# A change to a kernel

A Trainium2 kernel in Tile. Each change is traced through the code before it is run; then its result is given, and at the end why.

## The inputs

From the reference program:

~~~python
D_MODEL = 1024
BATCH = 1
SEQ = 256
DEPTH = 2
GRID_W = 64
CTX_LEN = 256
N_MIXERS = 2
N_EVEN = (DEPTH + 1) // 2
N_ODD = DEPTH // 2
CHUNK = 128
A_WIDTH = D_MODEL
A_GROUPS = 16
A_GROUP_CH = A_WIDTH // A_GROUPS
HEAD_DIM = 64
N_Q_HEADS = D_MODEL // HEAD_DIM
N_KV_HEADS = 4
Q_PER_KV = N_Q_HEADS // N_KV_HEADS
QKV_WIDTH = (N_Q_HEADS + 2 * N_KV_HEADS) * HEAD_DIM
WINDOW = 128
BLOCK = 128
ROPE_BASE = 10000.0
D_FF = (7 * D_MODEL) // 2
N_EXPERTS = 8
TOP_K = 2
EPS = 1e-6
NEG_INF = -1e30
kernel_name = 'hybrid_chunkmlp_swa_moe_dit'
_first_inputs = setup_inputs
_narrow_inputs = setup_inputs
~~~

The reference program's inputs, by name, type and shape:

~~~text
x: float32 [1, 256, 1024]
c: float32 [1, 1024]
ctx: float32 [1, 256, 1024]
c_ctx: float32 [1024]
ada_w: float32 [2, 1024, 6144]
ada_b: float32 [2, 6144]
norm_g: float32 [2, 2, 1024]
final_g: float32 [1024]
a_w_in: float32 [1, 1024, 2048]
a_v_g: float32 [1, 1024]
a_v_b: float32 [1, 1024]
a_w_s: float32 [1, 16, 128, 128]
a_b_s: float32 [1, 16, 128]
a_w_out: float32 [1, 1024, 1024]
b_w_qkv: float32 [1, 1024, 1536]
b_sink: float32 [1, 16]
b_w_out: float32 [1, 1024, 1024]
ffn_w_gate: float32 [1, 1024, 3584]
ffn_w_up: float32 [1, 1024, 3584]
ffn_w_down: float32 [1, 3584, 1024]
moe_w_router: float32 [1, 1024, 8]
moe_w_gate: float32 [1, 8, 1024, 3584]
moe_w_up: float32 [1, 8, 1024, 3584]
moe_w_down: float32 [1, 8, 3584, 1024]
~~~

## The kernel

This version passes the check below. Parts that the changes do not touch are left out, as marked.

~~~python
import numpy as np
import concourse.bass as bass
import concourse.tile as tile
from concourse import mybir
import concourse._compat as _compat
def _quiet(msg, *args, **kwargs):
    pass
_compat.warn_once_per_call_stack = _quiet
_compat.log.warn_once_per_call_stack = _quiet
F32 = mybir.dt.float32
F32R = mybir.dt.float32r
I32 = mybir.dt.int32
# ... lines 13 to 15 left out
PSUM = bass.MemoryType.PSUM
P = 128
D = 1024
DT = D // P
# ... lines 20 to 25 left out
NE = 8
# ... lines 27 to 70 left out
PARTS = {"S": (64, 1), "M": (32, 3)}
SLOTCAP = [P if m == "L" else PARTS[m][0] * PARTS[m][1] for m in MODES]
# ... lines 73 to 75 left out
def constants():
# ... lines 77 to 79 left out
    def add(name, a):
        nonlocal off
        a = np.asarray(a, np.float32).reshape(P, -1)
        CST[name] = (off, off + a.shape[1])
        off += a.shape[1]
# ... lines 85 to 92 left out
    for m, (n, k) in PARTS.items():
# ... lines 94 to 114 left out
def body(tc, nc, I, out, dbg=None):
# ... lines 116 to 118 left out
    V, A, PE = nc.vector, nc.scalar, nc.tensor
    from contextlib import ExitStack
    top = ExitStack()
    with top:
        con = top.enter_context(pool(name="con", bufs=1))
# ... lines 124 to 129 left out
        def s2t(dt=F32):
            return ph.tile([P, 512], dt, name="s2", bufs=S2)
        def wtile():
            return ph.tile([P, UNIT], F32R, name="w", bufs=4)
        def wpair():
            return [wtile() for _ in range(2)]
        def mm_ps(dt=F32):
            return psp.tile([P, 512], dt, name="mm", bufs=6)
        def tp_ps(dt=F32):
            return psp.tile([P, 512], dt, name="tp", bufs=2)
        def split(hi, lo, src):
            A.copy(hi, src)
            V.tensor_sub(lo, src, hi)
        def load_unit(src, shape):
            return fill(wst.tile([P, UNIT], F32, name="wst", bufs=3), src, shape)
        def view(t, shape):
            return t[:, :shape[0] * shape[1]].rearrange("p (a b) -> p a b", b=shape[1])
        def fill(t, src, shape):
            v = view(t, shape)
            cur["dma"] = nc.sync.dma_start(v, src).ins
            return v
        def weights(src, shape, load, pair, pieces):
            v = load(src, shape)
            hi, lo = (view(t, shape) for t in pair())
            size = shape[0] * shape[1] // pieces
            m = size // shape[1]
            for a in range(0, shape[0], max(m, 1)):
                w = min(shape[1], size)
                for b in range(0, shape[1], w):
# ... lines 159 to 172 left out
        class Stream:
# ... lines 174 to 178 left out
            def prepare(self, pair):
                src, shape, *pieces = self.units.pop(0)
                self.ready.append(weights(src, shape, self.how[0], pair, pieces[0] if pieces else self.pieces))
# ... lines 182 to 189 left out
        def by_rows(W, r0, k, c0, n):
            return W[r0:r0 + k * P, c0:c0 + n].rearrange("(k p) n -> p k n", p=P), (k, n)
# ... lines 192 to 204 left out
        cst = con.tile([P, SHORT], F32, name="cst")
        cst2 = hp.tile([P, CONST.shape[1] - SHORT], F32, name="cst2")
# ... lines 207 to 213 left out
        cc = s2t()[0:32, :P]
# ... lines 215 to 218 left out
        vec = s2t()[:, :P]
        nc.sync.dma_start(vec[0:96, :], I["ada_b"].rearrange("l (k p) -> (l k) p", p=P))
        nc.sync.dma_start(vec[96:128, :], I["norm_g"].rearrange("l n (k p) -> (l n k) p", p=P))
        sinkb = con.tile([P, NQ], F32, name="sinkb")
        fgrow = con.tile([DT, P], F32, name="fgrow")
        nsink = con.tile([P, NQ], F32, name="nsink")
        maskr = hp.tile([P, 2, P], F32R, name="maskr")
        wr = con.tile([P, DT, NE], F32, name="wr")
        def later_inputs():
            with tc.issue_after(cur["dma"]):
                nc.sync.dma_start(wr, I["moe_w_router"][0].rearrange("(k p) e -> p k e", p=P))
                nc.sync.dma_start(cst2, I["consts"][:, SHORT:])
                nc.sync.dma_start(sinkb, I["b_sink"].to_broadcast([P, NQ]))
# ... lines 232 to 240 left out
        epst = con.tile([P, 2], F32, name="epst")
# ... lines 242 to 246 left out
        A.activation(epst[:, 1:2], epst[:, 0:1], AF.Silu)
        warm = s2t()
        V.memset(warm, 0.0)
        wp = mm_ps()
# ... lines 251 to 256 left out
        cs = s2t()[0:32, :P]
# ... lines 258 to 263 left out
        def conditions():
            A.activation(cs[0:16, :], cc[0:16, :], AF.Silu)
            pt = tp_ps()
            PE.transpose(pt[:, 0:16], cs[0:16, :], ident[0:16, 0:16])
            V.tensor_copy(cT32[:, :, 0:2], pt[:, 0:16].rearrange("p (s k) -> p k s", s=2))
        def vectors():
            pt = tp_ps()
            PE.transpose(pt[:, 0:P], vec, ident)
            V.tensor_copy(vecT, pt[:, 0:P])
        def biases():
            pt = tp_ps()
            PE.transpose(pt[:, 0:32], cc, ident[0:32, 0:32])
            V.tensor_copy(bsT, pt[:, 0:32])
        def tokens_transposed(c):
            for h in range(2):
                pt = mm_ps() if h else tp_ps()
# ... lines 280 to 283 left out
                if c >= 2:
                    A.copy(dst, src)
                else:
                    cur["tt"] = V.tensor_copy(dst, src).ins
        firsts = [t[:, i * UNIT:(i + 1) * UNIT] for t in (bp.tile([P, SLOT], F32, name="b16", bufs=NB) for _ in range(2))
                  for i in range(2)][:NFIRST]
        def dense_load(src, shape):
            return fill(firsts.pop(0), src, shape) if firsts else load_unit(src, shape)
        vv = slot(F32, "p (t c) -> p t c", t=4)
        rB0 = hp.tile([P, T], F32, name="rb", bufs=1)
        r0 = con.tile([P, 3, 4], F32, name="r0")
        half = con.tile([P, 4], F32, name="half")
        V.memset(half, -0.5)
        def rpow(out_, in_):
            nc.gpsimd.tensor_tensor(out_, in_, half[:, :in_.shape[-1]], op=OP.pow)
        def squares(c):
            A.activation(vv[:, c, :], xtok[c], AF.Square, accum_out=r0[:, 0, c:c + 1])
        def first_scale(i):
            cs_ = slice(2 * i, 2 * i + 2)
            V.tensor_scalar(r0[:, 1, cs_], r0[:, 0, cs_], 1.0 / D, EPS, op0=OP.mult, op1=OP.add)
            rpow(r0[:, 2, cs_], r0[:, 1, cs_])
            dg = s2t()
# ... lines 306 to 308 left out
            pr = mm_ps()
# ... lines 310 to 317 left out
        identr = con.tile([P, P], F32R, name="identr")
        V.tensor_copy(identr, ident)
        modT = [con.tile([P, 48, 2], F32, name=f"modT{l}") for l in range(2)]
        G = [[con.tile([P, DT, 2], F32, name=f"G{l}{n}") for n in range(2)] for l in range(2)]
        g2row = con.tile([P, D], F32, name="g2row")
        def diagonals(column, m):
            dg = s2t()
# ... lines 325 to 327 left out
        def ada_first():
            sv = I["ada_w"][0].rearrange("(k p) (m d c) -> p k m d c", p=P, m=6, d=DT)
            for d in range(DT):
# ... lines 331 to 334 left out
                ps = mm_ps()
# ... lines 336 to 339 left out
                ev = s2t()
                V.tensor_copy(ev[:, :256], ps[:, :256])
                yield
                pt = tp_ps()
# ... lines 344 to 351 left out
                yield d
        def ada(l, cg):
            ps = mm_ps()
            for k in range(DT):
                u = load_unit(I["ada_w"][l, k * P:(k + 1) * P, cg * UNIT:(cg + 1) * UNIT].unsqueeze(1), (1, UNIT))
# ... lines 357 to 359 left out
                if k < DT - 1:
                    yield
            ev = s2t()
            V.tensor_copy(ev, ps)
            pt = tp_ps()
# ... lines 365 to 376 left out
            yield
        def ada_sum(l, pairs):
# ... lines 379 to 384 left out
            def finish(ps, b0):
                ev = s2t()
                V.tensor_copy(ev, ps)
                pt = tp_ps()
# ... lines 389 to 405 left out
            for pair in pairs:
                for w in range(2):
                    acc_ = [s2t() for _ in range(2)]
                    for kh in range(2):
# ... lines 410 to 417 left out
                        yield
                        n += 1
                        ready(n)
                    def sums(pair=pair, w=w, acc_=acc_):
                        if w == 0:
                            waiting[pair] = mm_ps()
# ... lines 424 to 426 left out
                    todo.append((n + ADA - 1, sums))
# ... lines 428 to 440 left out
        HS = (slice(0, 256), slice(256, 512))
        def stat(d, h):
            if d == 0:
                if h not in nst:
                    t = s2t()
                    nst.update({i: [t[:, HS[i]]] for i in range(2)})
                A.activation(nst[h][0], hT(0, h), AF.Square)
                return
            sq = s2t()[:, :256]
            A.activation(sq, hT(d, h), AF.Square)
# ... lines 451 to 454 left out
        def rtok(h):
            ps = mm_ps()
# ... lines 457 to 461 left out
            r = con.tile([P, 2, 2], F32, name="rn", bufs=2)
            V.tensor_scalar(r[:, 0, :], ps[:, 0:2], 1.0 / D, EPS, op0=OP.mult, op1=OP.add)
            rpow(r[:, 1, :], r[:, 0, :])
            return r[:, 1, :]
        def rnorm(h, r):
            dg = s2t()
            for c in range(2):
                cur["dg"] = V.tensor_scalar(dg[:, c * P:(c + 1) * P], ident, r[:, c:c + 1], None, op0=OP.mult).ins
            pr = mm_ps()
# ... lines 471 to 474 left out
        def modulated(l, n, d, h, rb):
            tmp = s2t()
            V.tensor_mul(tmp[:, :256], hT(d, h), rb)
            hn = s2t()[:, :256]
            A.activation(hn, tmp[:, :256], AF.Identity, bias=mod(l, 3 * n, d, h), scale=G[l][n][:, d, h:h + 1])
            return hn
        def hn_tiles():
            return [slot(F32R, "p (d t) -> p d t", d=DT) for _ in range(2)]
# ... lines 483 to 487 left out
        def project(hi, lo, evict, nfeed=0, look=1):
            ps = {}
            def mm(t, k):
                if k == 0:
                    ps[t] = mm_ps()
                ts = slice(t * P, (t + 1) * P)
# ... lines 494 to 502 left out
        def project_heads(hi, lo, toks, evict, after_k=None):
            u = stream.take()
            ps = {}
            def mm(t, k):
                if k == 0:
                    ps[t] = mm_ps()
                ts = slice(t * P, (t + 1) * P)
# ... lines 510 to 527 left out
        plan = [by_rows(Win, 512 * kh, 4, c0, 512) for c0 in (1024, 1536, 0, 512) for kh in range(2)]
# ... lines 529 to 534 left out
        plan += [by_rows(Wq, 0, 8, c0, 256) for c0 in (0, 256, 1024, 1280, 512, 768)]
# ... lines 536 to 547 left out
        vs_hi, vs_lo = (slot(F32R, "p (t c) -> p t c", t=4) for _ in range(2))
        ut = side_slot(F32, "p (t c) -> p t c", t=4)
        first = ada_first()
        def first_norm(d, h):
            t = s2t()
            tmp, hn = t[:, :256], t[:, 256:]
            V.tensor_mul(tmp, hT(d, h), rB0[:, HS[h]])
            A.activation(hn, tmp, AF.Identity, bias=mod(0, 0, d, h), scale=G[0][0][:, d, h:h + 1])
            split(hn_hi[:, d, HS[h]], hn_lo[:, d, HS[h]], hn)
        def first_project(evict):
# ... lines 558 to 560 left out
            def products(k, h):
                for t in (2 * h, 2 * h + 1):
                    if k == 0:
                        ps[t] = mm_ps()
                    ts = slice(t * P, (t + 1) * P)
# ... lines 566 to 578 left out
        def gelu_v(h):
            def f(t, ps):
                A.activation(vv[:, t, 512 * h:512 * h + 512], ps, AF.Gelu_apprx_tanh)
            return f
        def gelu_u(h):
            def f(t, ps):
                A.activation(ut[:, t, 512 * h:512 * h + 512], ps, AF.Gelu_apprx_tanh)
# ... lines 586 to 592 left out
        vgb, vbb = vgv[:, 0:D], vgv[:, D:2 * D]
        nc.sync.dma_start(vgb, I["a_v_g"].to_broadcast([P, D]))
        nc.sync.dma_start(vbb, I["a_v_b"].to_broadcast([P, D]))
        mv = con.tile([P, 4, 4], F32, name="bmv")
        for t in range(4):
            stt = con.tile([P, 2, 6], F32, name="bst", bufs=2)
# ... lines 599 to 612 left out
        for b in range(4):
            pt = tp_ps()
# ... lines 615 to 617 left out
        def spatial(d):
            ps = mm_ps().rearrange("p (g n c) -> p g n c", g=2, n=4)
            for g2 in range(2):
                g = 2 * d + g2
                cs_ = slice(64 * g, 64 * g + 64)
# ... lines 623 to 627 left out
        def gated(d):
            pt = tp_ps()
# ... lines 630 to 642 left out
        def out_proj(a, l, i, both, hooks, nfeed=0, each=None):
            full = slice(0, T) if both else HS[0]
            hs = (0, 1) if both else (0,)
            def mm(ps, u, d, k, sl):
                ds_ = slice((d % 2) * P, (d % 2) * P + P)
# ... lines 648 to 655 left out
            for b in range(2):
                u = stream.take(ahead_)
                feed(nfeed)
                ps = [mm_ps() for _ in range(2)]
# ... lines 660 to 662 left out
                for d2 in range(2):
                    for h in hs:
                        done(ps[d2], 2 * b + d2, h)
            u = []
            ps = [mm_ps() for _ in range(4)]
            for h in hs:
                for d in range(4, DT):
# ... lines 670 to 678 left out
                    if h == hs[-1] and d - 4 in hooks:
# ... lines 680 to 700 left out
        def ffn_down(a, hooks):
            u = []
            for run in (((0,), (1,)) if hooks else ((0, 1),)):
                sl = slice(HS[run[0]].start, HS[run[-1]].stop)
                for d in range(DT):
# ... lines 706 to 709 left out
                    with behind("dg"):
                        wh, wl = u[d // 4]
                        ps = mm_ps()
                        ds_ = slice(d % 4 * P, d % 4 * P + P)
# ... lines 714 to 724 left out
        for g in range(7):
            a = slot(F32R, "p (i f t) -> p i f t", i=2, f=4)
            sg = {}
            def gate_up_mm(ps, u, f, k, sl):
                fs = slice(f * P, f * P + P)
                mm3(ps[:, sl], u[0][:, k, fs], u[1][:, k, fs], hn_hi[:, k, sl], hn_lo[:, k, sl], k == 0, k == DT - 1)
            def evict(which, f, ps):
                if which == "g":
                    sg[f] = s2t()
                    A.activation(sg[f], ps, AF.Silu)
# ... lines 735 to 737 left out
            for which in ("g", "u"):
                if g == 0 and which == "g":
                    u = []
                    ps = []
                    for fh in range(2):
                        u.append(stream.take(TK[fh]))
                        ps += [mm_ps() for _ in range(2)]
# ... lines 745 to 758 left out
                for fh in range(2):
                    u = stream.take(2)
                    feed(FEED.get((g, which, fh), 1))
                    for f2 in range(2):
                        ps = mm_ps()
                        for k in range(DT):
                            gate_up_mm(ps, u, f2, k, slice(0, T))
# ... lines 766 to 770 left out
        vt = g2row.rearrange("p (t c) -> p t c", t=4)
# ... lines 772 to 778 left out
        def rope(ps, c, nh):
            w = nh * 64
            t1 = s2t()
            t2 = s2t()
            co = C("cos")[:, c * 64:c * 64 + 64]
            si = C("sin")[:, c * 64:c * 64 + 64]
            V.tensor_mul(t1[:, :w].rearrange("p (h e) -> p h e", e=64), ps[:, :w].rearrange("p (h e) -> p h e", e=64),
                         co.unsqueeze(1).to_broadcast([P, nh, 64]))
# ... lines 787 to 789 left out
            for b in range(2):
                for a in range(2):
                    V.tensor_mul(tv[:, :, a, b, :], pv[:, :, a, 1 - b, :],
                                 sv[:, a, b, :].unsqueeze(1).to_broadcast([P, nh, 16]))
            V.tensor_add(t1[:, :w], t1[:, :w], t2[:, :w])
            return t1[:, :w]
        def k_evict(t, ps):
            k = rope(ps, t, NKV) if t < 2 else ps[:, 0:256]
            kk = k.rearrange("p (h e) -> p h e", e=64)
            ks = [s2t(F32R).rearrange("p (h a e) -> p h a e", h=NKV, a=2) for _ in range(2)]
            A.copy(ks[0][:, :, 0, :], kk)
            A.copy(ks[0][:, :, 1, :], kk)
            for i in range(2):
                V.tensor_sub(ks[1][:, :, i, :], kk, ks[0][:, :, 0, :])
            for i in range(2):
                pt = tp_ps(F32R)
# ... lines 806 to 810 left out
                else:
                    A.copy(kT[:, i, :, t * P:(t + 1) * P], src)
        def v_evict(t, ps):
            A.copy(vt[:, t, :], ps[:, :256])
        def q_evict(kvh):
            def f(t, ps):
                q = rope(ps, t, 4).rearrange("p (h e) -> p h e", e=64)
                qs = s2t(F32R).rearrange("p (h a e) -> p h a e", h=4, a=2)
                A.copy(qs[:, :, 0, :], q)
                V.tensor_sub(qs[:, :, 1, :], q, qs[:, :, 0, :])
                pt = tp_ps(F32R)
                for h in range(4):
                    PE.transpose(pt[:, h * P:h * P + P], qs[:, h, :, :].rearrange("p a e -> p (a e)"), identr)
                A.copy(qT[kvh][:, :, t * P:(t + 1) * P], pt.bitcast(F32).rearrange("p (h t) -> p h t", h=4))
            return f
        def scores(b, g):
            kvh, qc = batches[b]
            if g == 0:
# ... lines 829 to 831 left out
                else:
                    pp[b] = [s2t() for h4 in range(4)]
            p_ = pp[b][2 * g:2 * g + 2]
            mx = con.tile([P, 6, 2], F32, name="mx", bufs=6)
            sc = {}
            for i in range(2):
                ps = mm_ps()
# ... lines 839 to 842 left out
                ks_ = slice((1 - qc) * P, (2 - qc) * P)
                PE.matmul(ps[:, ks_], identr, maskr[:, qc, :], start=False, stop=True)
                V.tensor_reduce(mx[:, 0, i:i + 1], ps, axis=AX.X, op=OP.max, negate=True)
            hs = slice(4 * kvh + 2 * g, 4 * kvh + 2 * g + 2)
            V.scalar_tensor_tensor(mx[:, 2, :], mx[:, 0, :], 0.125, nsink[:, hs], op0=OP.mult, op1=OP.min)
            V.tensor_add(mx[:, 3, :], sinkb[:, hs], mx[:, 2, :])
            for i in range(2):
                A.activation(p_[i], sc[i], AF.Exp, bias=mx[:, 2, i:i + 1], scale=0.125,
                             accum_out=mx[:, 4, i:i + 1])
            A.activation(mx[:, 3, :], mx[:, 3, :], AF.Exp)
            V.tensor_add(mx[:, 4, :], mx[:, 4, :], mx[:, 3, :])
            V.reciprocal(mx[:, 5, :], mx[:, 4, :])
            for i in range(2):
# ... lines 856 to 858 left out
                elif h4 in SCACT:
                    A.activation(p_[i], p_[i], AF.Copy, scale=mx[:, 5, i:i + 1])
                else:
                    V.tensor_scalar(p_[i], p_[i], mx[:, 5, i:i + 1], None, op0=OP.mult)
        def transposed(b, h4):
            pt = mm_ps() if h4 in TMM else tp_ps()
            for kc in range(4):
                PE.transpose(pt[:, kc * P:kc * P + P], pp[b][h4][:, kc * P:kc * P + P], ident)
            pr, par = divmod(h4, 2)
            dst = pTs[:, b % 2, :, par, pr, :]
            src = pt.rearrange("p (k q) -> p k q", k=4)
            if h4 in TACT:
                A.copy(dst, src)
            else:
                V.tensor_copy(dst, src)
        def values(b):
            kvh, qc = batches[b]
            pT = pTs[:, b % 2]
            ps = mm_ps()
# ... lines 878 to 881 left out
            qs_ = slice(qc * P, (qc + 1) * P)
            split(oT[:, 0, 2 * kvh:2 * kvh + 2, qs_], oT[:, 1, 2 * kvh:2 * kvh + 2, qs_],
# ... lines 884 to 894 left out
        def query_products(i):
# ... lines 896 to 899 left out
            ts = slice(t * P, (t + 1) * P)
            later[i] = mm_ps()
# ... lines 902 to 917 left out
        class Expert:
            def __init__(self, mode, col, arrays, e=None):
                self.mode, self.col, self.arrays, self.e = mode, col, arrays, e
                self.ya = None
            def slice(self, which, r0, k, c0, n, long=False):
                W = I["moe_w_" + which][0]
                rows_ = "(p k)" if long else "(k p)"
                if self.e is not None:
                    return W[self.e][r0:r0 + k * P, c0:c0 + n].rearrange(f"{rows_} n -> p k n", p=P)
                w = W[bass.ds(slot_expert(self.col), 1), r0:r0 + k * P, c0:c0 + n]
                if long:
                    return w.rearrange("e (p k) n -> (e p) k n", p=P)
                return w.rearrange("e (k p) n -> p (e k) n", p=P)
            def long(self, w):
                return self.mode != "M" or w == 1024
# ... lines 933 to 938 left out
        def expert_units(exs):
            last = None
            for ex in exs:
                c0 = 0
                for w in CH:
                    k = 2 * 1024 // w
                    for which in ("gate", "up"):
                        for r0 in range(0, D, k * P):
                            yield ex, (which, r0, k, c0, w), (k, w)
                    if last is not None:
                        yield from down_units(*last)
                    last = ex, c0, w
                    c0 += w
            yield from down_units(*last)
        def down_units(ex, c0, w):
            for r0 in range(c0, c0 + w, 2 * P):
                yield ex, ("down", r0, 2, 0, D, ex.long(w)), (2, D)
        SIZES = {"xgb": 2 * UNIT, "sg": UNIT // 2}
        def fill_halves(tiles, src, shape):
            k, n = shape
            return [fill(t, src[:, k // 2 * i:k // 2 * (i + 1)], (k // 2, n)) for i, t in enumerate(tiles)]
        def in_halves(v):
            k = v.shape[1] // 2
# ... lines 962 to 969 left out
        def source(u):
            ex, what, shape = u
            return ex.slice(*what), shape
# ... lines 973 to 977 left out
        def stages():
            i = len(loaded)
            split_ends = max((j for j, u in enumerate(units) if u[0].mode == "L"), default=0)
            while True:
                for n in CYCLE:
                    if n == "wd" and (i <= split_ends or "rest" in cur):
                        continue
                    if i < LEAVE.get(n, i + 1):
                        i += 1
                        yield n
# ... lines 988 to 994 left out
        def stage_load(n, u, behind_):
            src, shape = source(u)
            with tc.issue_after(last_early) if behind_ else ExitStack():
                if n == "hx":
                    return fill_halves(early["hx"], src, shape)
                if n in early:
                    return in_halves(fill(early[n], src, shape))
                p = {"wst": wst, "wst3": cur.get("wst3"), "wd": mp}[n]
                return in_halves(fill(p.tile([P, UNIT], F32, name=n, bufs=BUFS[n]), src, shape))
        class Halves:
# ... lines 1005 to 1008 left out
            def half(self):
                if self.raw is None:
                    u = self.units.pop(0)
                    self.raw = [moe_load(u), u[2], u[0].mode]
                v, (k, n), mode = self.raw
# ... lines 1014 to 1016 left out
                if mode != "L":
# ... lines 1018 to 1022 left out
                size = k // 2 * n
                hi, lo = (t[:, j * size:(j + 1) * size].rearrange("p (a b) -> p a b", b=n) for j in range(2))
# ... lines 1025 to 1029 left out
            def take(self):
                self.ahead(2)
                r = [self.ready.pop(0) for _ in range(2)]
                self.ahead(LH)
                return r
        def raw_row(u, k):
            m = u[0].shape[1]
            return u[k // m][:, k % m, :]
        def row(u, k):
            m = u[0][0].shape[1]
# ... lines 1040 to 1042 left out
        wrg = con.tile([P, DT, NE], F32, name="wrg")
        wrb = con.tile([P, 2, NE], F32, name="wrb")
        ws = s2t()[:, :DT * NE].rearrange("p (k e) -> p k e", k=DT)
        V.tensor_mul(ws, wr, modT[1][:, 24:32, 0:1].to_broadcast([P, DT, NE]))
        V.tensor_mul(wrg, wr, G[1][1][:, :, 0:1].to_broadcast([P, DT, NE]))
        V.tensor_reduce(wrb[:, 0, :], ws.rearrange("p k e -> p e k"), axis=AX.X, op=OP.add)
        pb = mm_ps()
        PE.matmul(pb[:, :NE], ones, wrb[:, 0, :], start=True, stop=True)
        V.tensor_copy(wrb[:, 1, :], pb[:, :NE])
        lgp = mm_ps()
        acct = {(c, h): s2t() for c in range(2) for h in range(2)}
        def acc(c, h):
            return sums[:, c, 512 * h:512 * h + 512]
        def token_major(h):
            for c in range(2):
                pt = tp_ps()
                for d in range(4):
                    PE.transpose(pt[:, d * P:d * P + P], hT(4 * h + d, 0)[:, c * P:(c + 1) * P], ident)
                A.copy(acct[c, h], pt)
# ... lines 1062 to 1071 left out
        def keep_warm(n):
            ps = mm_ps()
            with tc.issue_after(cur["pe"]):
                for i in range(n):
                    PE.matmul(ps, identr, identr.unsqueeze(1).to_broadcast([P, 4, P]), start=True, stop=True)
# ... lines 1077 to 1080 left out
        lg = con.tile([P, 2, NE], F32, name="lg")
        side = ph.tile([P, 4096], F32, name="side", bufs=1)
        early["side0"], early["side1"] = side[:, :UNIT], side[:, UNIT:]
        sums = early["side1"].rearrange("p (c d) -> p c d", c=2)
# ... lines 1085 to 1100 left out
        rank = con.tile([P, 2, NE], F32, name="rank")
        routed = con.tile([P, 4, 2, NE], F32, name="routed")
        pos, sel, selr, gates = (routed[:, i] for i in range(4))
        low = C("lower").rearrange("p (a b) -> p a b", a=NE).unsqueeze(1).to_broadcast([P, 2, NE, NE])
        other = lg.unsqueeze(2).to_broadcast([P, 2, NE, NE])
        mine = lg.unsqueeze(3).to_broadcast([P, 2, NE, NE])
        ta = s2t()[:, :4 * NE * NE].rearrange("p (c a b) -> p c a b", c=2, a=NE)
# ... lines 1108 to 1112 left out
        before, tied = ta[:, :, :, NE:], ta[:, :, :, :NE]
        V.tensor_tensor(tied, other, mine, op=OP.is_equal)
        V.tensor_tensor(before, other, mine, op=OP.is_gt)
        V.tensor_mul(tied, tied, low)
        V.tensor_reduce(rank, ta, axis=AX.X, op=OP.add)
        V.tensor_scalar(sel, rank, 1.5, None, op0=OP.is_lt)
        V.scalar_tensor_tensor(selr, rank, 1.5, rt.unsqueeze(2).to_broadcast([P, 2, NE]), op0=OP.is_lt, op1=OP.mult)
        g2ps = [mm_ps() for _ in range(2)]
        with tc.issue_after(cur["pe"]):
            for m in range(2):
                cur["pe"] = PE.matmul(g2ps[m], ones, gains[m], start=True, stop=True).ins
            for m in range(2):
                A.copy(g2row[:, 512 * m:512 * m + 512], g2ps[m])
        keep_warm(WARM[0])
        pp_ = mm_ps()
# ... lines 1128 to 1131 left out
        mosti = con.tile([P, 1], I32, name="mosti")
        ordi = con.tile([P, NE], I32, name="ordi")
        capE = con.tile([P, NE], F32, name="capE")
        slots = con.tile([P, 4, 2, NE], F32, name="slots")
        def gating():
            rs = con.tile([P, 2, 4], F32, name="rs")
            V.tensor_reduce(rs[:, :, 0], lg, axis=AX.X, op=OP.max, negate=True)
            for c in range(2):
                A.activation(gates[:, c, :], lg[:, c, :], AF.Exp, bias=rs[:, c, 0:1], scale=1.0)
            yield
# ... lines 1142 to 1144 left out
            V.tensor_mul(gates, gates, rs[:, :, 2:3].to_broadcast([P, 2, NE]))
            pc = tp_ps()
            PE.matmul(pc[:, 0:8], ones, sel[:, 0, :], start=True, stop=False)
            PE.matmul(pc[:, 0:8], ones, sel[:, 1, :], start=False, stop=True)
            yield
            cnt = con.tile([P, NE], F32, name="cnt")
            V.tensor_copy(cnt, pc[:, 0:8])
            ranks = con.tile([P, NE], F32, name="ranks")
            low = C("lower").rearrange("p (a b) -> p a b", a=NE)
            tb = s2t()[:, :2 * NE * (NE - 1)].rearrange("p (a b) -> p a b", a=NE)
            less, tied = tb[:, :, :NE - 1], tb[:, :, NE - 1:]
            theirs = cnt[:, 1:].unsqueeze(1).to_broadcast([P, NE, NE - 1])
            own = cnt.unsqueeze(2).to_broadcast([P, NE, NE - 1])
# ... lines 1158 to 1162 left out
            yield
            M = con.tile([P, NE, NE], F32, name="M")
            V.tensor_tensor(M, ranks.unsqueeze(1).to_broadcast([P, NE, NE]),
                            C("slotrank").unsqueeze(2).to_broadcast([P, NE, NE]), op=OP.is_equal)
            tm = s2t().rearrange("p (a s e) -> p a s e", a=NE, s=NE)
            V.tensor_tensor(tm, routed.rearrange("p q c e -> p (q c) e").unsqueeze(2).to_broadcast([P, NE, NE, NE]),
                            M.unsqueeze(1).to_broadcast([P, NE, NE, NE]), op=OP.mult)
            V.tensor_reduce(slots.rearrange("p q c s -> p (q c) s"), tm, axis=AX.X, op=OP.add)
            yield
            t = s2t()
            t1, t2 = (t[:, i * 64:i * 64 + 64].rearrange("p (a b) -> p a b", a=NE) for i in range(2))
            o = t[:, 128:128 + NE]
            V.tensor_tensor(t1, M, C("iota")[:, :NE].unsqueeze(1).to_broadcast([P, NE, NE]), op=OP.mult)
            V.tensor_reduce(o, t1, axis=AX.X, op=OP.add)
            V.tensor_copy(ordi, o)
            V.tensor_tensor(t2, M.rearrange("p s e -> p e s"), C("slotcap").unsqueeze(1).to_broadcast([P, NE, NE]), op=OP.mult)
            V.tensor_reduce(capE, t2, axis=AX.X, op=OP.add)
            yield
# ... lines 1181 to 1185 left out
        def one_hot(oh, ex, value, n=P):
# ... lines 1187 to 1189 left out
        def gather(ex, first=False):
            if ex.mode != "L":
                yield from gather_raw(ex, first)
                return
            oh = s2t()[:, :2 * P].rearrange("p (c s) -> p c s", c=2)
            one_hot(oh, ex, 2)
            for _ in range(GY):
                yield
# ... lines 1198 to 1201 left out
            for d0 in range(0, DT, n):
                tmp = s2t()[:, :n * P]
                ps = mm_ps() if first and d0 % 4 else tp_ps()
                for a in range(n):
                    for c in range(2):
                        h, d = divmod(d0 + a, 4)
                        PE.matmul(ps[:, a * P:(a + 1) * P], acct[c, h][:, d * P:(d + 1) * P], oh[:, c, :],
                                  start=(c == 0), stop=(c == 1))
                yield
                for a in range(n):
# ... lines 1212 to 1214 left out
                    else:
                        A.activation(dst, src, AF.Identity, bias=b, scale=g)
                tmp = tmp.rearrange("p (d s) -> p d s", s=P)
                A.copy(xg[:, 0, d0:d0 + n, :], tmp)
# ... lines 1219 to 1221 left out
                yield
# ... lines 1223 to 1225 left out
        def low(xg, d0, tmp):
            n = tmp.shape[1]
            V.tensor_sub(xg[:, 1, d0:d0 + n, :], tmp, xg[:, 0, d0:d0 + n, :])
        def gather_raw(ex, first):
            n = SLOTCAP[ex.col]
            oh = s2t()[:, :2 * n].rearrange("p (c s) -> p c s", c=2)
            one_hot(oh, ex, 2, n)
            for _ in range(GY):
                yield
            ex.tile = ph.tile([P, UNIT], F32, name="w", bufs=4)
            ex.xg = ex.tile[:, :DT * n].rearrange("p (d s) -> p d s", d=DT)
            for d0 in range(0, DT, 4):
                ps = tp_ps()
                for d in range(d0, d0 + 4):
                    for c in range(2):
                        h, i = divmod(d, 4)
                        PE.matmul(ps[:, (d - d0) * n:(d - d0 + 1) * n], acct[c, h][:, i * P:(i + 1) * P], oh[:, c, :],
                                  start=(c == 0), stop=(c == 1))
                yield
# ... lines 1245 to 1247 left out
        def back_raw(ex):
            dg = s2t().rearrange("p (a c t) -> p a c t", a=2, c=2)
# ... lines 1250 to 1252 left out
            for _ in range(GY):
                yield
            pt = tp_ps()
            PE.matmul(pt, ones, dg.rearrange("p a c t -> p (a c t)"), start=True, stop=True)
            yield
            k = PARTS[ex.mode][1]
            ex.oht = ex.tile[:, UNIT - 256 * k:].rearrange("p (k t) -> p k t", k=k)
            held = s2t()
            A.copy(held, pt)
            for i in range(k):
                V.scalar_tensor_tensor(ex.oht[:, i, :], held[:, :256], C("place" + ex.mode)[:, i:i + 1], held[:, 256:],
                                       op0=OP.is_equal, op1=OP.mult)
        def scaled_rows(ex, ps, d0, k, n, first):
            for d in range(k):
# ... lines 1267 to 1269 left out
                else:
                    A.activation(dst, src, AF.Identity, bias=b, scale=g)
        def gather_back(ex):
            if ex.mode != "L":
                yield from back_raw(ex)
                return
            oh = s2t(F32R)[:, :2 * P].rearrange("p (c s) -> p c s", c=2)
            one_hot(oh, ex, 1)
            for _ in range(GY):
                yield
            ex.oht = s2t(F32R)[:, :2 * P]
            pt = tp_ps(F32R)
            for c in range(2):
                PE.transpose(pt[:, c * P:(c + 1) * P], oh[:, c, :], identr)
            yield
            A.copy(ex.oht, pt[:, :2 * P].bitcast(F32))
            ex.gs = con.tile([P, 1], F32, name="gs", bufs=2)
            pg = tp_ps()
            for c in range(2):
                PE.matmul(pg[:, :NE], oh[:, c, :].bitcast(F32), ex.arrays[3][:, c, :], start=(c == 0), stop=(c == 1))
            yield
            V.tensor_copy(ex.gs, pg[:, ex.col:ex.col + 1])
        RB = {}
        for ex in order:
            ex.arrays = [(slots if ex.col else routed)[:, i] for i in range(4)]
        for _ in gather(order[0], True):
# ... lines 1296 to 1306 left out
        def raw_banks(ex, w):
            n, k = PARTS[ex.mode]
            size = D * n // P
            per = 512 // size
            banks = [mm_ps() for _ in range(-(-k // per))]
            place = [(banks[t // per], size * (t % per), t % per == 0, t % per == per - 1 or t == k - 1) for t in range(k)]
            hw = w * n // P
            views = [b.rearrange("p (t x) -> p t x", x=size)[:, :min(per, k - per * i), :hw] for i, b in enumerate(banks)]
            return place, views
        def columns(place, xs, wrow, n, start, stop):
            w = wrow.shape[-1] * n // P
            for (ps, c0, first, last), x in zip(place, xs):
                for g in range(P // n):
                    PE.matmul(ps[n * g:n * g + n, c0:c0 + w], x, wrow[:, w * g:w * g + w],
                              start=start and first, stop=stop and last)
        def gate_up(ex, w, steps=()):
            per = 2 * 1024 // w
            raw = ex.mode != "L"
            if raw:
                place, ps = raw_banks(ex, w)
                n, nt = PARTS[ex.mode]
            else:
                ps = [mm_ps() for _ in range(w // 512)]
            steps = list(steps)
            units_left = DT // per
            for k0 in range(0, DT, per):
                for _ in range(-(-len(steps) // units_left)):
                    steps.pop(0)()
                units_left -= 1
                u = unit()
                for k in range(k0, k0 + per):
                    start, stop = k == 0, k == DT - 1
                    if raw:
                        columns(place, [ex.xg[:, k, n * t:n * t + n] for t in range(nt)], raw_row(u, k - k0), n, start, stop)
                        continue
                    wh, wl = row(u, k - k0)
                    for c in range(w // 512):
                        cs_ = slice(512 * c, 512 * c + 512)
                        mm3(ps[c], ex.xg[:, 0, k, :], ex.xg[:, 1, k, :], wh[:, cs_], wl[:, cs_], start, stop)
            return ps
        def transposed_rows(ex, w):
            a = RB["sg"]
            def block_of(c0, f):
                if not ex.long(w):
                    return a[:, c0 + f * P:c0 + (f + 1) * P]
                f0 = c0 + f // 2 * 2 * P
                return a[:, f0:f0 + 2 * P].rearrange("p (i two) -> p two i", two=2)[:, f % 2, :]
            if ex.mode == "L":
                at = RB["at"].rearrange("p i (f s) -> p i f s", s=P)
                def block(b):
                    pt = tp_ps()
                    for f in range(4):
                        PE.transpose(pt[:, f * P:f * P + P], block_of(512 * b, f), ident)
                    split(at[:, 0, 4 * b:4 * b + 4, :], at[:, 1, 4 * b:4 * b + 4, :], pt.rearrange("p (f s) -> p f s", f=4))
                return [lambda b=b: block(b) for b in range(w // 512)], at
            n, k = PARTS[ex.mode]
            nb = w * n // P // P
            size = D * n // P
            blocks = [(t, f) for t in range(k) for f in range(nb)]
            at = {}
            def some_blocks(bs):
                pt = tp_ps()
                dst = s2t()[:, :len(bs) * P]
                for i, (t, f) in enumerate(bs):
                    PE.transpose(pt[:, i * P:i * P + P], block_of(size * t, f), ident)
                    at[t, f] = dst[:, i * P:i * P + P].rearrange("p (h s) -> p h s", s=n)
                A.copy(dst, pt[:, :len(bs) * P])
            return [lambda b=b: some_blocks(blocks[b:b + 4]) for b in range(0, len(blocks), 4)], at
        def down(ex, j, w, at):
            nf = w // P
            raw = ex.mode != "L"
            if raw:
                n, nt = PARTS[ex.mode]
                nb = nf * n // P
            if ex.ya is None:
                if raw:
                    ex.place, ex.ya = raw_banks(ex, D)
                else:
                    ex.ya = [mm_ps() for _ in range(2)]
            for f in range(nf):
                if f % 2 == 0:
                    u = unit()
                start, stop = (j, f) == (0, 0), (j, f) == (len(CH) - 1, nf - 1)
                if raw:
                    columns(ex.place, [at[t, f % nb][:, f // nb, :] for t in range(nt)], raw_row(u, f % 2), n, start, stop)
                    continue
                wh, wl = row(u, f % 2)
                for c in range(2):
                    cs_ = slice(512 * c, 512 * c + 512)
                    mm3(ex.ya[c], at[:, 0, f, :], at[:, 1, f, :], wh[:, cs_], wl[:, cs_], start, stop)
        def scaled(ex):
            if ex.mode == "L":
                ys = [s2t() for _ in range(2)]
                for c, y in enumerate(ys):
# ... lines 1401 to 1421 stand in the diff
                if ex.mode == "L":
                    for h in range(2):
                        split(RB["yh"][:, h, 0], RB["yh"][:, h, 1], y[h])
                        yield
                else:
                    yield
                    yield
                for a in range(2):
                    ps = [tp_ps(), mm_ps()]
                    if ex.mode != "L":
                        scattered(ps, ex, y, a)
                    else:
                        for c in range(2):
                            for i in range(2):
                                PE.matmul(ps[c], ex.oht[:, c * P:(c + 1) * P], RB["yh"][:, a, i], start=(i == 0), stop=(i == 1))
                    yield
                    for b in range(2):
                        c, h = (a, b) if ex.mode != "L" else (b, a)
                        V.tensor_add(acc(c, h), acct[c, h] if initial else acc(c, h), ps[b])
                    yield
            extras.append(steps())
        def broadcast_row(dst, column):
            for m in range(2):
                dg = diagonals(column, m)
                yield
                yield
                pb = tp_ps()
                PE.matmul(pb, ones, dg, start=True, stop=True)
                yield
                V.tensor_copy(dst[:, 512 * m:512 * m + 512], pb)
        def output_tiles():
            t = ph.tile([P, UNIT], F32, name="w", bufs=4)
            RB["fg"], RB["junk"] = t[:, :D], t[:, D:]
            pt = tp_ps()
            PE.transpose(pt[:, 0:DT], fgrow, ident[0:DT, 0:DT])
            yield
            fgT = con.tile([P, DT], F32, name="fgT")
            V.tensor_copy(fgT, pt[:, 0:DT])
            yield from broadcast_row(RB["fg"], lambda d: fgT[:, d:d + 1])
            RB["out"] = ph.tile([P, 2, D], F32, name="w", bufs=4)
            RB["fs"] = con.tile([P, 2, 8], F32, name="fs")
        def normalized(c, each=lambda h: None):
            fs, o = RB["fs"], RB["out"]
            for h in range(2):
                each(h)
                A.activation(RB["junk"][:, 512 * c:512 * c + 512], acc(c, h), AF.Square, accum_out=fs[:, c, h:h + 1])
            V.tensor_scalar(fs[:, c, 4:5], fs[:, c, 0:1], 1.0 / D, EPS, op0=OP.mult, op1=OP.add)
            V.scalar_tensor_tensor(fs[:, c, 5:6], fs[:, c, 1:2], 1.0 / D, fs[:, c, 4:5], op0=OP.mult, op1=OP.add)
            rpow(fs[:, c, 7:8], fs[:, c, 5:6])
        def written(c):
            fs, o = RB["fs"], RB["out"]
            for h in range(2):
                hs = slice(512 * h, 512 * h + 512)
                V.scalar_tensor_tensor(o[:, c, hs], acc(c, h), fs[:, c, 7:8], RB["fg"][:, hs], op0=OP.mult, op1=OP.mult)
                nc.sync.dma_start(out[0, c * P:(c + 1) * P, hs], o[:, c, hs])
        def chunk(ex, j, w, pend):
            steps, at = transposed_rows(pend[0], pend[2]) if pend is not None else ((), None)
            ps = gate_up(ex, w, steps)
            if "sg" not in RB:
                RB["sg"] = mp.tile([P, 1024], F32, name="sg", bufs=1)
                RB["at"] = mp.tile([P, 2, 1024], F32R, name="at", bufs=1)
            if ex.mode == "L":
                a = [RB["sg"][:, 512 * i:512 * i + 512] for i in range(len(ps))]
            else:
                a = [RB["sg"][:, 512 * i:512 * i + 512].rearrange("p (t x) -> p t x", x=D * PARTS[ex.mode][0] // P)
                     [:, :p.shape[1], :p.shape[2]] for i, p in enumerate(ps)]
            for x, p in zip(a, ps):
                A.activation(x, p, AF.Silu)
            ps = gate_up(ex, w)
            for x, p in zip(a, ps):
                V.tensor_mul(x, x, p)
            if pend is not None:
                down(*pend, at)
                if pend[1] == len(CH) - 1:
                    if "yh" not in RB:
                        RB["yh"] = mp.tile([P, 2, 2, 512], F32R, name="yh", bufs=1)
                    combine(pend[0], pend[0] is order[0])
        def run(exs):
            pend = None
            for i, ex in enumerate(exs):
                for j, w in enumerate(CH):
                    if j == 1:
                        extras.append(gather_back(ex))
                        if i == NE - 1 and ex is order[-1]:
                            extras.append(output_tiles())
                    if j == 2 and i + 1 < len(exs):
                        extras.append(gather(exs[i + 1]))
                    chunk(ex, j, w, pend)
                    pend = ex, j, w
            steps, at = transposed_rows(ex, w)
# ... lines 1512 to 1523 stand in the diff
            ps = {(c, h): tp_ps() if h else mm_ps() for c in range(2) for h in range(2)}
            for c in range(2):
                scattered([ps[c, h] for h in range(2)], ex, y, c)
            for c in range(2):
                normalized(c, lambda h: V.tensor_add(acc(c, h), acc(c, h), ps[c, h]))
            for c in range(2):
                written(c)
        over = nc.values_load(mosti[0:1, 0:1], min_val=0, max_val=1)
        with tc.If(over > 0):
            cur["rest"] = True
            past = con.tile([P, 2, NE], F32, name="past")
            V.tensor_sub(past, pos, capE.unsqueeze(1).to_broadcast([P, 2, NE]))
            rest = [Expert("L", e, [past, sel, selr, gates], e) for e in range(NE)]
            moe_stream.units = list(expert_units(rest))
            with tc.manual_schedule(engines=MOE):
                for _ in gather(rest[0]):
                    pass
                run(rest)
                combine(rest[-1], False)
                extras.append(output_tiles())
                while extras:
                    for _ in extras.pop(0):
                        pass
                for c in range(2):
                    normalized(c)
                for c in range(2):
                    written(c)
        extra.__exit__(None, None, None)
        moe.__exit__(None, None, None)
_INS = ["x", "c", "ctx", "c_ctx", "ada_w", "ada_b", "norm_g", "final_g", "a_w_in", "a_v_g", "a_v_b", "a_w_s", "a_b_s",
        "a_w_out", "b_w_qkv", "b_sink", "b_w_out", "ffn_w_gate", "ffn_w_up", "ffn_w_down", "moe_w_router", "moe_w_gate",
        "moe_w_up", "moe_w_down"]
def kernel(**inputs):
    import concourse.bacc as _bacc
    from concourse.bass_utils import run_bass_kernel_spmd as _run
    nc = _bacc.Bacc("TRN2", target_bir_lowering=False, num_devices=1, dynamic_dma_scratch_size=1024)
    arrays = {f"in_{n}_dram": np.ascontiguousarray(inputs[n]) for n in _INS}
    arrays["in_consts_dram"] = CONST
    I = {n: nc.dram_tensor(f"in_{n}_dram", arrays[f"in_{n}_dram"].shape, F32, kind="ExternalInput").ap()
         for n in _INS + ["consts"]}
    out = nc.dram_tensor("out_0_dram", (1, 256, D), F32, kind="ExternalOutput").ap()
    with tile.TileContext(nc) as tc:
        body(tc, nc, I, out)
    r = _run(nc, [arrays], core_ids=[0])
    return r.results[0]["out_0_dram"]
~~~

## The check

Each version is built for the chip and then run in the instruction-level simulator with its race detector on. The run must end, and the outputs must be finite and agree with the reference within bounds. A version can fail by a data race, a semaphore race, a deadlock, NaN or inf, wrong values, a read of memory that it has not written, or a refusal by the build. The simulator fills memory that was never written with NaN and refuses most reads of bytes that still belong to an earlier tile. Tile gives a tile its slot at its first write; tiles of one tag take their slots in the order in which the code first writes them, while other ready work may be reordered; a deadlock over slots is found when the kernel is built. The race detector takes semaphore waits and drains, with what follows from them, as order. Queue order serves between TensorE's matmuls and transposes, except in the row-tile case below; on another engine it does not order a compute instruction's write after an earlier compute instruction's read, whatever the distance. It also counts as data races, when nothing orders them, two engines on one PSUM bank and 32-partition quadrant, reads included; two matmuls from different row tiles of one tiling mode into one bank and quadrant; and two Pool instructions in which different Q7 cores both read or both write the same 16 partitions, the cores being counted from each operand's start partition. A wait on an engine's compute instruction covers its earlier compute instructions. Most reads of SBUF or PSUM bytes last written under another tensor's name are refused, padding included.

## Change 1, to the kernel above

~~~diff
--- before.py
+++ after.py
@@ -1401,21 +1401,23 @@
                     V.scalar_tensor_tensor(y, ex.ya[c], ex.gs, g2row[:, 512 * c:512 * c + 512], op0=OP.mult, op1=OP.mult)
                 return ys
             n, k = PARTS[ex.mode]
-            ys = [s2t() for _ in range(k)]
+            size = D * n // P
+            per = 512 // size
+            tiles = [s2t() for _ in range(-(-k // per))]
+            ys = [tiles[i // per][:, size * (i % per):size * (i % per) + size] for i in range(k)]
             for (ps, c0, _, _), y in zip(ex.place, ys):
-                if n == 64:
-                    for h in range(2):
-                        hs = slice(64 * h, 64 * h + 64)
-                        V.tensor_mul(y[hs, :], ps[hs, :], g2row[hs, 512 * h:512 * h + 512])
-                else:
-                    V.tensor_mul(y.rearrange("p (a b) -> p a b", a=2),
-                                 ps[:, c0:c0 + 256].unsqueeze(1).to_broadcast([P, 2, 256]), g2quarter)
+                V.tensor_mul(y, ps[:, c0:c0 + size], g2part[ex.mode])
             return ys
         def scattered(ps, ex, ys, c):
+            n = PARTS[ex.mode][0]
+            w = D * n // P
+            quads = [q for b in range(512 // w) for q in range(b, P // n, 512 // w)]
             for i, y in enumerate(ys):
-                for h in range(2):
-                    hs = slice(64 * h, 64 * h + 64)
-                    PE.matmul(ps[h], ex.oht[hs, i, c * P:(c + 1) * P], y[hs, :], start=(i == 0), stop=(i == len(ys) - 1))
+                for q in quads:
+                    hs = slice(n * q, n * q + n)
+                    h, c0 = divmod(w * q, 512)
+                    PE.matmul(ps[h][:, c0:c0 + w], ex.oht[hs, i, c * P:(c + 1) * P], y[hs, :],
+                              start=(i == 0 and c0 == 0), stop=(i == len(ys) - 1 and c0 + w == 512))
         def combine(ex, initial):
             y = scaled(ex)
             def steps():
@@ -1512,12 +1514,13 @@
             for step in steps:
                 step()
             down(*pend, at)
-        g2quarter = con.tile([P, 2, 256], F32, name="g2quarter")
-        V.memset(g2quarter, 0.0)
+        g2part = {m: con.tile([P, D * n // P], F32, name="g2part" + m) for m, (n, _) in PARTS.items()}
         with tc.manual_schedule(engines=MOE):
             extras.append(gating())
-            for q in range(4):
-                A.copy(g2quarter[32 * q:32 * q + 32, q % 2, :], g2row[32 * q:32 * q + 32, 256 * q:256 * q + 256])
+            for m, (n, _) in PARTS.items():
+                w = D * n // P
+                for q in range(P // n):
+                    A.copy(g2part[m][n * q:n * q + n, :], g2row[n * q:n * q + n, w * q:w * q + w])
             run(order)
             ex = order[-1]
             y = scaled(ex)
~~~

### Trace

1. The diff, hunk by hunk.
- Hunk 1, `scaled`: the k separate `s2t()` tiles become `ceil(k/per)` tiles cut into `size`-wide pieces; one `V.tensor_mul` per piece reads PSUM `ps[:, c0:c0+size]` and the new `g2part[mode]`.
- Hunk 1, `scattered`: matmuls now take n-partition operands (64 or 32) and write w-column pieces of `ps[h]`; `start` and `stop` depend on `c0`.
- Hunk 2: `g2quarter` and its memset go; `g2part` S and M (pool `con`) are filled by ScalarE copies from `g2row`.

2. Numbers. Mode S: n=64, k=1, size=512, per=1, one tile, `ys[0]` = columns 0:512. Mode M: n=32, k=3, size=256, per=2, two tiles; `ys` = tile0[0:256], tile0[256:512], tile1[0:256]. `raw_banks(ex, D)` gives the places (bank0, 0), (bank0, 256), (bank1, 0), so `c0:c0+256` matches each piece. Fewer `s2` tiles are live than before (2 against 3), so slot pressure falls.

3. Who writes `g2part` before it is read? S: q=0 copies partitions 0:64 from `g2row` columns 0:512, q=1 partitions 64:128 from 512:1024; all of [128, 512] is covered. M: q=0..3 copy partitions 32q:32q+32 from columns 256q:256q+256; all of [128, 256] is covered. The copies stand before `run(order)`, where `scaled` is first called. `g2row` was fully written by `A.copy(g2row[:, 512*m:...], g2ps[m])`. The removed memset served only the zero halves of `g2quarter`, and those have no counterpart now. `con` grows by 3072 − 2048 = 1024 bytes per partition; the total cannot be formed from the printed lines.

4. Is `V.tensor_mul` legal and right? It has one PSUM input and one SBUF input, all from partition 0, fp32. `columns` writes `ps[n*g:n*g+n, c0:c0+w]` from weight columns `w*g:w*g+w`, so partition group g holds output columns w·g onward, which is the slice `g2part` holds on those partitions. The unwritten half tile1[256:512] is never read, since `ys` names only 0:256 there.

5. `scattered`, mode S. w=512, `512//w`=1, `quads`=[0, 1]. q=0: partitions 0:64, h=0, c0=0; q=1: partitions 64:128, h=1, c0=0. Both have start and stop set. These are the same two matmuls as before: each row tile has its own bank, `ps = [tp_ps(), mm_ps()]`.

6. `scattered`, mode M. w=256, `512//w`=2, `P//n`=4. b=0 gives `range(0,4,2)` = 0, 2; b=1 gives 1, 3. `quads`=[0, 2, 1, 3].
- i=0: q=0 rows 0:32 → `ps[0][:, 0:256]`, start; q=2 rows 64:96 → `ps[1][:, 0:256]`, start; q=1 rows 32:64 → `ps[0][:, 256:512]`; q=3 rows 96:128 → `ps[1][:, 256:512]`.
- i=1: same order, no start, no stop.
- i=2: same order, stop on q=1 and q=3.

7. Do the written-bits give the right sums? The output has 128 partitions, because `ex.oht[hs, i, c*P:(c+1)*P]` has 128 columns. The Trainium skill, page "PSUM — Partial Sum Buffer", states that a first matmul clears the bits over the whole bank on the quadrants it writes, and that a later matmul overwrites where bits are clear. So q=0 at i=0 clears bank `ps[0]`, q=1 overwrites columns 256:512, and trips 1 and 2 accumulate. The single `start` per bank is the working idiom with disjoint columns; in issue order the values would be right. That `place` repeats per 32 partitions rests on `constants()`, which is left out; the old zero-half form needed the same layout.

8. Do two row tiles now share a bank? The Trainium skill, page "TensorE: Matmul & The Clock Gate", states that the row position of a matmul comes from the start partition of its operands, and that 32-row operands in distinct row groups run concurrently. In mode M, bank `ps[0]` receives q=0 (row tile 0, partitions 0:32) and q=1 (row tile 32, partitions 32:64), both with 32 rows and 128 output partitions, hence one tiling mode, all four quadrants. Bank `ps[1]` receives row tiles 64 and 96 likewise. The PSUM page warns that different row tiles cannot access one bank at once and that software must synchronise them; disjoint columns do not help. In the old code `ps[0]` saw only rows 0:64 and `ps[1]` only rows 64:128.

9. What orders q=0 and q=1 on trip i=0? The order [0, 2, 1, 3] places one matmul, into the other bank, between them. That is queue distance only, and the check excludes queue order across row tiles. Could a semaphore wait order them? The q=1 matmul reads `ex.oht[32:64, 0]` and `ys[0][32:64]`. Those were written by the whole-partition `V.scalar_tensor_tensor` in `back_raw` and the whole-partition `V.tensor_mul` in `scaled`, both already needed by q=0. Such waits are on VectorE work that does not depend on q=0, so they do not cover its completion. Tile gives two TensorE instructions on one bank queue order only. The diff adds no drain, no wait and no separate PSUM tile per row tile. The pair is unordered, and the same holds for q=2 with q=3, and for q=1 with the next trip's q=0.

10. Is the mode M path executed? `MODES` is left out. The printed code carries `PARTS["M"]`, `self.mode != "M"` and, in the passing version, `g2quarter` built only for n=32, which points to slots of mode M in `order`. Every expert of `order` except the last goes through `combine`, and the last through the closing `scattered` loop, all outside `tc.If(over > 0)`. In the closing loop `ps[c, 0]` is an `mm` tile and `ps[c, 1]` a `tp` tile, with the same sharing.

11. Could the build refuse first? Operand start partitions are 0, 32, 64 and 96, the same for both operands, and the tensor page lists those four as tile positions. The ScalarE copies at 32q existed in that form for `g2quarter`, with input and output on equal partitions. Moving size 256 fits a bank. Whether the builder itself rejects start partition 96 for a matmul operand, or row tiles sharing a bank, is not shown by the printed lines.

12. Remaining places. `V.tensor_add(acc(c, h), ..., ps[b])` reads the full 512 columns, all written by trip 0, and depends on the matmuls through the tile. The `rest` experts are mode L and do not touch the new code. No tag gains tiles, so no slot cycle arises.

13. Weighing. Coverage, indices and written-bits close in steps 3 to 7. The fault that stays open is step 9: matmuls from row tiles 0 and 32 into one bank and quadrant with only queue order between them, present on every schedule as soon as a mode M expert is scattered. A refusal at build time would come earlier but has no support in the printed lines. The forecast is a data race of the PSUM bank kind in `scattered`.

Verdict before the run: it fails with a data race (chance of passing: 10 in 100).

### Result

The version failed with a data race.

~~~text
PsumBankConflict: PSUM bank conflict (core 0): PE WRITE(tp_10595) and the earlier PE WRITE(tp_10595) both use PSUM bank 7, partitions 0-31, and nothing orders them: the earlier instruction is PE instruction #6599 and engine PE is only synchronized with PE instructions through #6548. PSUM collision: two Tensor Engine matmuls from different row tiles (stationary operands at SBUF partitions 0 and 32, tiling mode 32x128) write the same PSUM bank quadrant (partitions 0-127 and 0-127) without ordering. The PE array runs different row tiles of one tiling mode concurrently; on trn2 this is NRT error 1004 (PSUM_COLLISION) at 4 or more fp32 columns per matmul and silently wrong sums at 1-2 columns.
Prior Instruction I-10597 :  PE Matmult wait:S[Activation_49]>=792 out=[dt.float32@tp_10595_set:[[512, 128], [1, 256]]] in=[dt.float32@s2_10524_set:[[512, 32], [1, 256]], dt.float32@w_8842_set+1280:[[2048, 32], [1, 128]]] start_tensor_calc=True stop_tensor_calc=False tile_size=(32, 128) tile_position=(0, 0) 
Current Instruction I-10599 :  PE Matmult out=[dt.float32@tp_10595_set+256:[[512, 128], [1, 256]]] in=[dt.float32@s2_10524_set+16384:[[512, 32], [1, 256]], dt.float32@w_8842_set+66816:[[2048, 32], [1, 128]]] start_tensor_calc=False stop_tensor_calc=False tile_size=(32, 128) tile_position=(32, 0) 
~~~

## Trying a fix

Step 9 found it: I-10597 is q=0 (tile_position (0, 0)), I-10599 is q=1 (tile_position (32, 0), output +256), both in `tp_10595`, bank 7. Each bank must receive one row tile; the closing loop shares the slip, so its sums move too.

~~~diff
--- before.py
+++ after.py
@@ -1409,14 +1409,19 @@
                 V.tensor_mul(y, ps[:, c0:c0 + size], g2part[ex.mode])
             return ys
-        def scattered(ps, ex, ys, c):
+        def scattered(ps, ex, ys, a):
             n = PARTS[ex.mode][0]
             w = D * n // P
-            quads = [q for b in range(512 // w) for q in range(b, P // n, 512 // w)]
+            cs, q0 = ((a,), 0) if w == 512 else ((0, 1), 2 * a)
             for i, y in enumerate(ys):
-                for q in quads:
-                    hs = slice(n * q, n * q + n)
-                    h, c0 = divmod(w * q, 512)
-                    PE.matmul(ps[h][:, c0:c0 + w], ex.oht[hs, i, c * P:(c + 1) * P], y[hs, :],
-                              start=(i == 0 and c0 == 0), stop=(i == len(ys) - 1 and c0 + w == 512))
+                for j, c in enumerate(cs):
+                    for b in range(2):
+                        hs = slice(n * (q0 + b), n * (q0 + b) + n)
+                        PE.matmul(ps[b][:, w * j:w * j + w], ex.oht[hs, i, c * P:(c + 1) * P], y[hs, :],
+                                  start=(i == 0 and j == 0), stop=(i == len(ys) - 1 and j == len(cs) - 1))
+            return [(c, *divmod(w * (q0 + b), 512), ps[b][:, w * j:w * j + w]) for j, c in enumerate(cs) for b in range(2)]
+        def added(parts, initial):
+            for c, h, c0, src in parts:
+                cols = slice(c0, c0 + src.shape[-1])
+                V.tensor_add(acc(c, h)[:, cols], (acct[c, h] if initial else acc(c, h))[:, cols], src)
         def combine(ex, initial):
             y = scaled(ex)
@@ -1432,13 +1437,12 @@
                     ps = [tp_ps(), mm_ps()]
                     if ex.mode != "L":
-                        scattered(ps, ex, y, a)
+                        parts = scattered(ps, ex, y, a)
                     else:
                         for c in range(2):
                             for i in range(2):
                                 PE.matmul(ps[c], ex.oht[:, c * P:(c + 1) * P], RB["yh"][:, a, i], start=(i == 0), stop=(i == 1))
+                        parts = [(b, a, 0, ps[b][:, :]) for b in range(2)]
                     yield
-                    for b in range(2):
-                        c, h = (a, b) if ex.mode != "L" else (b, a)
-                        V.tensor_add(acc(c, h), acct[c, h] if initial else acc(c, h), ps[b])
+                    added(parts, initial)
                     yield
             extras.append(steps())
@@ -1526,8 +1530,9 @@
             y = scaled(ex)
             ps = {(c, h): tp_ps() if h else mm_ps() for c in range(2) for h in range(2)}
+            parts = []
             for c in range(2):
-                scattered([ps[c, h] for h in range(2)], ex, y, c)
+                parts += scattered([ps[c, h] for h in range(2)], ex, y, c)
             for c in range(2):
-                normalized(c, lambda h: V.tensor_add(acc(c, h), acc(c, h), ps[c, h]))
+                normalized(c, lambda h: added([p for p in parts if p[:2] == (c, h)], False))
             for c in range(2):
                 written(c)
~~~

In mode M each bank now holds one row tile q=2a+b, with tokens c=0 in columns 0:256 and c=1 in 256:512. One start per bank still serves. Over two rounds all four q reach both c. Tiles, slots and yields keep their counts; mode M gets eight 256-column adds instead of four 512-column ones. Bank reuse waits for these adds. The remaining risk is a wrong index or another hidden fault, and it weighs little. Chance of passing: 88 in 100.

The patched version passed the check.

The run confirms that the build takes the patch, no race is reported and the outputs agree; it was not run on a chip. It cures the fault by giving each bank one row tile, where a wait between the two row tiles would also have served, and it keeps the 32-row operands. It gives up some batching: eight narrower adds in mode M. "the closing loop shares the slip" holds only if its expert is mode M, which rests on the left-out `order`; that hunk was not tested alone.

## Why change 1 failed

Two row tiles of one tiling mode may not write one PSUM bank and quadrant unless something other than queue order separates them. The rule stands in the message and in the Trainium skill, "PSUM — Partial Sum Buffer". Before the change, `hs = slice(64 * h, 64 * h + 64)` paired with `ps[h]` gave each bank a single row tile.

A chip would be harmed if the pair overlaps; the same page reports the collision error at four or more fp32 columns per matmul, and these matmuls write 256. A chip run: not run.

The trace in hindsight. Steps 8 and 9 decided it: they named the two row tiles in `ps[0]` on trip i=0 and found no wait between them.

Step 10 inferred that mode M is executed although `MODES` is left out; the 32-row tiles of the message confirm it. The bank belongs to a `tp` tile written by row tiles 0 and 32, so the pair arose in `combine`, where `ps[0]` is `tp_ps()`; in the closing loop a `tp` tile stands as `ps[1]` and would get row tiles 64 and 96. The same sharing in the closing loop follows from the code only for a mode M expert there, and no run shows whether the last of `order` is one.

Step 7 left the layout of `place` open; the first run stopped at the race, and the patched version, which keeps that layout, gave values that agree. The doubt of step 11 is settled: the build accepted start partition 96 and the shared bank. The space sum left open in step 3 fitted. The patched version showed no second fault.

To carry over. When a change narrows matmul operands to 32- or 64-partition slices, list for each PSUM tile the start partitions of the operands that write it; two different row tiles of one tiling mode in one bank and quadrant need separate tiles, or a wait or an explicit drain between them, whatever the columns or the issue distance.
